# A change to a kernel

A Trainium2 kernel in Tile for eight cores. Each change is traced through the code before it is run; then its result is given, and at the end why.

## The reference

~~~python
import math
import jax, jax.numpy as jnp
from jax import lax
import numpy as np
D_MODEL = 1024
BATCH = 1
SEQ = 512
DEPTH = 1
DEC_BATCH = 1
DEC_SEQ = 1024
PAST_LEN = 128
MIX_WIDTH = D_MODEL
HEAD_DIM = 64
N_HEADS = 8
N_KV = 2
GROUP = N_HEADS // N_KV
ATTN_WIDTH = N_HEADS * HEAD_DIM
CONV_CH = MIX_WIDTH - ATTN_WIDTH
CONV_K = 31
WINDOW = 128
BLOCK = 128
N_BUCKETS = 32
MAX_DISTANCE = 128
D_FF = 2816
FFN_CONV_K = 3
PROJ_WIDTH = ATTN_WIDTH + 2 * N_KV * HEAD_DIM + 2 * CONV_CH
EPS = 1e-6
NEG = -1e30
kernel_name = "hybrid_bidir_window_gqa_conformer_convffn"
def _rmsnorm(x, g):
    x32 = x.astype(jnp.float32)
    y = x32 * lax.rsqrt(jnp.mean(x32 * x32, axis=-1, keepdims=True) + EPS)
    return (y * g.astype(jnp.float32)).astype(x.dtype)
def _layernorm(x, g, b):
    x32 = x.astype(jnp.float32)
    mu = jnp.mean(x32, axis=-1, keepdims=True)
    xc = x32 - mu
    y = xc * lax.rsqrt(jnp.mean(xc * xc, axis=-1, keepdims=True) + EPS)
    return (y * g.astype(jnp.float32) + b.astype(jnp.float32)).astype(x.dtype)
def _dwconv(x, w, b):
    k = w.shape[0]
    pad = (k - 1) // 2
    y = lax.conv_general_dilated(
        x, w[:, None, :].astype(x.dtype), window_strides=(1,), padding=[(pad, pad)],
        dimension_numbers=("NWC", "WIO", "NWC"), feature_group_count=x.shape[-1])
    return y + b.astype(x.dtype)
def _t5_buckets(rel):
    nb = N_BUCKETS // 2
    ret = (rel > 0).astype(jnp.int32) * nb
    n = jnp.abs(rel)
    max_exact = nb // 2
    nf = jnp.maximum(n, 1).astype(jnp.float32)
    large = max_exact + (jnp.log(nf / max_exact) / math.log(MAX_DISTANCE / max_exact)
                         * (nb - max_exact)).astype(jnp.int32)
    large = jnp.minimum(large, nb - 1)
    return ret + jnp.where(n < max_exact, n, large)
def _band_bias(rel_bias):
    qi = jnp.arange(BLOCK, dtype=jnp.int32)[:, None]
    kj = jnp.arange(3 * BLOCK, dtype=jnp.int32)[None, :] - BLOCK
    rel = kj - qi
    vals = rel_bias.astype(jnp.float32)[_t5_buckets(rel)]
    vals = jnp.transpose(vals, (2, 0, 1)).reshape(N_KV, GROUP, BLOCK, 3 * BLOCK)
    band = jnp.abs(rel) <= WINDOW
    return vals, band
def _band_blocks(t, nb):
    b = t.shape[0]
    tp = jnp.pad(t, ((0, 0), (BLOCK, BLOCK), (0, 0), (0, 0))).reshape(b, nb + 2, BLOCK, N_KV, HEAD_DIM)
    return jnp.concatenate([tp[:, :-2], tp[:, 1:-1], tp[:, 2:]], axis=2)
def _window_attn(q, k, v, bias, band, sink):
    b, s, _ = q.shape
    nb = s // BLOCK
    qb = q.reshape(b, nb, BLOCK, N_KV, GROUP, HEAD_DIM)
    kb = _band_blocks(k.reshape(b, s, N_KV, HEAD_DIM), nb)
    vb = _band_blocks(v.reshape(b, s, N_KV, HEAD_DIM), nb)
    kpos = jnp.arange(nb)[:, None] * BLOCK + jnp.arange(3 * BLOCK)[None, :] - BLOCK
    kvalid = (kpos >= 0) & (kpos < s)
    mask = band[None] & kvalid[:, None, :]
    sc = jnp.einsum("bnqhgd,bnkhd->bnhgqk", qb, kb,
                    preferred_element_type=jnp.float32) * (HEAD_DIM ** -0.5)
    sc = sc + bias[None, None]
    sc = jnp.where(mask[None, :, None, None], sc, NEG)
    sk = sink.astype(jnp.float32).reshape(N_KV, GROUP, 1, 1)
    m = jnp.maximum(jnp.max(sc, axis=-1, keepdims=True), sk)
    p = jnp.exp(sc - m)
    denom = jnp.sum(p, axis=-1, keepdims=True) + jnp.exp(sk - m)
    p = (p / denom).astype(v.dtype)
    o = jnp.einsum("bnhgqk,bnkhd->bnqhgd", p, vb)
    return o.reshape(b, s, ATTN_WIDTH)
def _trunk(x, bias, band, norm_attn_g, w_in, attn_sink, conv_dw_w, conv_dw_b, conv_ln_g,
           conv_ln_b, w_out, norm_ffn_g, w_up, ffn_dw_w, ffn_dw_b, w_down, norm_final_g):
    kv_w = N_KV * HEAD_DIM
    for l in range(DEPTH):
        h = _rmsnorm(x, norm_attn_g[l])
        z = h @ w_in[l]
        q = z[..., :ATTN_WIDTH]
        k = z[..., ATTN_WIDTH:ATTN_WIDTH + kv_w]
        v = z[..., ATTN_WIDTH + kv_w:ATTN_WIDTH + 2 * kv_w]
        c0 = ATTN_WIDTH + 2 * kv_w
        ca = z[..., c0:c0 + CONV_CH]
        cb = z[..., c0 + CONV_CH:]
        a_out = _window_attn(q, k, v, bias, band, attn_sink[l])
        c = ca * jax.nn.sigmoid(cb)
        c = _dwconv(c, conv_dw_w[l], conv_dw_b[l])
        c = jax.nn.silu(_layernorm(c, conv_ln_g[l], conv_ln_b[l]))
        x = x + jnp.concatenate([a_out, c], axis=-1) @ w_out[l]
        h = _rmsnorm(x, norm_ffn_g[l])
        u = _dwconv(h @ w_up[l], ffn_dw_w[l], ffn_dw_b[l])
        x = x + (jax.nn.silu(u[..., :D_FF]) * u[..., D_FF:]) @ w_down[l]
    return _rmsnorm(x, norm_final_g)
def setup_float32(seed: int = 0) -> dict:
    key = jax.random.key(0)
    ks = jax.random.split(key, 20)
    f32 = jnp.float32
    nrm = lambda k, shape, scale: jax.random.normal(k, shape, f32) * scale
    return {
        "x_prompt": nrm(ks[0], (BATCH, SEQ, D_MODEL), 1.0),
        "x_sample": nrm(ks[1], (DEC_BATCH, DEC_SEQ, D_MODEL), 1.0),
        "rel_bias": nrm(ks[2], (N_BUCKETS, N_HEADS), 0.5),
        "norm_attn_g": 1.0 + nrm(ks[3], (DEPTH, D_MODEL), 0.02),
        "w_in": nrm(ks[4], (DEPTH, D_MODEL, PROJ_WIDTH), D_MODEL ** -0.5),
        "attn_sink": nrm(ks[5], (DEPTH, N_HEADS), 0.5),
        "conv_dw_w": nrm(ks[6], (DEPTH, CONV_K, CONV_CH), CONV_K ** -0.5),
        "conv_dw_b": nrm(ks[7], (DEPTH, CONV_CH), 0.02),
        "conv_ln_g": 1.0 + nrm(ks[8], (DEPTH, CONV_CH), 0.02),
        "conv_ln_b": nrm(ks[9], (DEPTH, CONV_CH), 0.02),
        "w_out": nrm(ks[10], (DEPTH, MIX_WIDTH, D_MODEL), MIX_WIDTH ** -0.5),
        "norm_ffn_g": 1.0 + nrm(ks[11], (DEPTH, D_MODEL), 0.02),
        "w_up": nrm(ks[12], (DEPTH, D_MODEL, 2 * D_FF), D_MODEL ** -0.5),
        "ffn_dw_w": nrm(ks[13], (DEPTH, FFN_CONV_K, 2 * D_FF), FFN_CONV_K ** -0.5),
        "ffn_dw_b": nrm(ks[14], (DEPTH, 2 * D_FF), 0.02),
        "w_down": nrm(ks[15], (DEPTH, D_FF, D_MODEL), D_FF ** -0.5),
        "norm_final_g": 1.0 + nrm(ks[16], (D_MODEL,), 0.02),
    }
def reference_float32(x_prompt, x_sample, rel_bias, norm_attn_g, w_in, attn_sink, conv_dw_w, conv_dw_b,
              conv_ln_g, conv_ln_b, w_out, norm_ffn_g, w_up, ffn_dw_w, ffn_dw_b, w_down,
              norm_final_g):
    bias, band = _band_bias(rel_bias)
    y_prompt = _trunk(x_prompt, bias, band, norm_attn_g, w_in, attn_sink, conv_dw_w, conv_dw_b,
                      conv_ln_g, conv_ln_b, w_out, norm_ffn_g, w_up, ffn_dw_w, ffn_dw_b, w_down,
                      norm_final_g)
    y_sample = _trunk(x_sample, bias, band, norm_attn_g, w_in, attn_sink, conv_dw_w, conv_dw_b,
                      conv_ln_g, conv_ln_b, w_out, norm_ffn_g, w_up, ffn_dw_w, ffn_dw_b, w_down,
                      norm_final_g)
    return (y_prompt, y_sample)
_drawn_inputs = setup_float32
def setup_float32(seed=0):
    import zlib
    import numpy as np
    out = dict(_drawn_inputs(seed))
    spreads = {}
    factors = {'norm_attn_g': 5.847,
     'attn_sink': 8.0,
     'conv_dw_b': 13.579,
     'conv_ln_g': 20.672,
     'conv_ln_b': 20.55,
     'norm_ffn_g': 10.892,
     'ffn_dw_b': 11.234,
     'norm_final_g': 23.557}
    for name, (base, spread) in spreads.items():
        noise = np.random.default_rng([zlib.crc32(name.encode()), seed]).standard_normal(out[name].shape)
        drawn = base * np.exp(spread * noise) if base else spread * noise
        out[name] = __import__('jax').numpy.asarray(drawn.astype(out[name].dtype))
    for name, factor in factors.items():
        out[name] = (out[name] * factor).astype(out[name].dtype)
    return out
def setup_inputs():
    return {k: jnp.asarray(v).astype(jnp.bfloat16) for k, v in setup_float32(0).items()}
def reference(**inputs):
    out = reference_float32(**{k: v.astype(jnp.float32) for k, v in inputs.items()})
    return jax.tree.map(lambda v: v.astype(jnp.bfloat16), out)
~~~

## The kernel

This version passes the check below.

~~~python
import math
import numpy as np
import ml_dtypes
import concourse.bass as bass
import concourse.tile as tile
from concourse import mybir
from concourse.libnrt import PhysicalAddress, logical_to_physical_core_id
from concourse.replica_groups import get_dma_mask_from_physical
F32 = mybir.dt.float32
BF = mybir.dt.bfloat16
ALU = mybir.AluOpType
ACTF = mybir.ActivationFunctionType
AX = mybir.AxisListType
ENG = mybir.EngineType
NB = ml_dtypes.bfloat16
D = 1024
NCORE = 8
OWN = 192
HALO = 129
WIN = OWN + 2 * HALO
NT = 4
TR = [128, 128, 128, WIN - 384]
NQ = OWN + 2
DFF = 2816
NF = DFF // 128
EPS = 1e-6
NEG = -1e30
SEQ_EDGES = (0, 512, 1536)
NSEG = 198
PIECES = ((0, 64), (64, 64), (128, 32), (160, 32))
def input_shard_spec():
    return {}
def _seq(tok):
    tok = np.asarray(tok)
    return (tok >= 0).astype(int) + (tok >= 512).astype(int) + (tok >= 1536).astype(int)
def _buckets(rel):
    nb = 16
    ret = (rel > 0).astype(np.int32) * nb
    n = np.abs(rel)
    me = nb // 2
    nf = np.maximum(n, 1).astype(np.float32)
    large = me + (
        np.log(nf / np.float32(me)) / np.float32(math.log(128 / me)) * np.float32(nb - me)
    ).astype(np.int32)
    large = np.minimum(large, nb - 1)
    return ret + np.where(n < me, n, large)
def _tables():
    t = {}
    ident = np.eye(128, dtype=np.float32)
    rev = ident[:, ::-1]
    m32 = (np.arange(128)[:, None] % 32 == np.arange(32)[None, :]).astype(np.float32)
    t["cst"] = np.concatenate([ident, rev, m32], 1).astype(NB)
    p = np.arange(128)
    t["pair"] = np.concatenate([p[:, None] % n == p[None, :] % n for n in (64, 32)], 1).astype(np.float32)
    rel = np.arange(512) - 255
    oh = np.zeros((33, 512), np.float32)
    oh[_buckets(rel), np.arange(512)] = 1.0
    oh[32] = np.where(np.abs(rel) <= 128, 0.0, NEG)
    t["oh"] = oh.astype(NB)
    sel = np.zeros((31, 4, 8), np.float32)
    for k in range(31):
        sel[k, k % 4, k // 4] = 0.5
    t["sel"] = sel.reshape(31, 32).astype(NB)
    am = np.zeros((NCORE, 128, 706), np.float32)
    cm = np.zeros((NCORE, 256 + NSEG), np.float32)
    for r in range(NCORE):
        a, b = OWN * r, OWN * r + 128
        p = np.arange(128)
        q1 = _seq(a - 1 + 127 - p)[:, None]
        k1 = _seq(a - 129 + np.arange(384))[None, :]
        q2 = _seq(a + 127 + 65 - p[:66])[:, None]
        k2 = _seq(a - 1 + np.arange(322))[None, :]
        am[r, :, :384] = np.where(q1 == k1, 0.0, NEG)
        am[r, :66, 384:] = np.where(q2 == k2, 0.0, NEG)
        cm[r, :160] = _seq(a - 16 + np.arange(160)) == _seq(a)
        cm[r, 160:256] = _seq(b - 15 + np.arange(96)) == _seq(b)
        for s in range(3):
            ref = _seq(a) if s < 2 else _seq(b)
            cm[r, 256 + 66 * s : 256 + 66 * s + 66] = _seq(a - 1 + 64 * s + np.arange(66)) == ref
    t["am"] = am.astype(NB)
    t["cm"] = cm.astype(NB)
    t["z"] = np.zeros((128, D), np.float32).astype(NB)
    return t
def _pieces(r):
    out = []
    w = 0
    while w < WIN:
        g = OWN * r - HALO + w
        end = min(WIN, (w // 128 + 1) * 128)
        if g < 0:
            src, row, n = 2, 0, -g
        elif g < 512:
            src, row, n = 0, g, 512 - g
        elif g < 1536:
            src, row, n = 1, g - 512, 1536 - g
        else:
            src, row, n = 2, 0, WIN
        n = min(n, end - w)
        out.append((w // 128, w % 128, n, src, row))
        w += n
    return out
def send_to_rank0(tc, cc, sem, gat, y):
    for arm in tc.SwitchCoreId([ENG.Pool], n=256):
        r = arm.logical % NCORE
        base = arm.logical - r
        phys = [logical_to_physical_core_id(base + i, arm.node_id_4) for i in range(NCORE)]
        if r:
            to = PhysicalAddress.from_phys(phys[0], node_id=arm.node_id_4)
            mask = get_dma_mask_from_physical(phys[r], phys[0])
            cc.remote_dma(gat[r], y, remote_sem=sem, pid=to.pnc, routing_id=to.rid, dma_engine_mask=mask)
        else:
            total = sum(bin(get_dma_mask_from_physical(phys[i], phys[0])).count("1") for i in range(1, NCORE))
            cc.wait_inc(sem, total, acquire=[gat[:]])
def kernel(tc, ins, outs):
    nc = tc.nc
    V, S, G, T, SY = nc.vector, nc.scalar, nc.gpsimd, nc.tensor, nc.sync
    tab = {k: nc.inline_tensor(v, name=f"tab_{k}") for k, v in _tables().items()}
    w_in, w_out, w_up, w_dn = ins["w_in"], ins["w_out"], ins["w_up"], ins["w_down"]
    with (
        tc.sbuf_pool(name="wts", bufs=1) as wp,
        tc.sbuf_pool(name="cst", bufs=1) as cp,
        tc.sbuf_pool(name="act", bufs=1) as ap_,
        tc.sbuf_pool(name="wup", bufs=5) as up_,
        tc.psum_pool(name="ps", bufs=1) as pp,
        tc.tile_pool(name="dr", bufs=1, space=bass.MemoryType.DRAM) as dp,
    ):
        def mm_tile(shape, dt=F32, name="mm"):
            return pp.tile(shape, dt, tag="mm", bufs=4, name=name)
        def s_tile(shape, name="s"):
            return pp.tile(shape, F32, tag="s", bufs=4, name=name)
        sq_done = []
        def rsqrt(dst, src, scale=1.0):
            n = src.shape[0]
            sq_done[:] = [S.activation(dst, src, ACTF.Sqrt, scale=scale, bias=epst[0:n, :])]
            V.reciprocal(dst, dst)
        gat = [nc.dram_tensor(f"gat{i}", (NCORE, 128, n * D // 128), BF) for i, (t0, n) in enumerate(PIECES)]
        xt = [ap_.tile([128, D], BF, name=f"xt{t}") for t in range(NT)]
        am = ap_.tile([128, 706], BF, name="am")
        cmk = cp.tile([128, 256 + NSEG], BF, name="cmk")
        rows1 = cp.tile([8, 128], BF, name="rows1")
        cst = cp.tile([128, 288], BF, name="cst")
        ident, rev, m32 = cst[:, 0:128], cst[:, 128:256], cst[:, 256:288]
        epst = cp.tile([128, 1], F32, name="epst")
        V.memset(epst[:], EPS)
        epst2 = cp.tile([128, 1], F32, name="epst2")
        half = cp.tile([128, 1], F32, name="half")
        V.memset(half[:], -0.5)
        rb = cp.tile([33, 8], BF, name="rb")
        V.memset(rb[:], 1.0)
        oh = cp.tile([33, 512], BF, name="oh")
        G.dma_start(out=rb[0:32, :], in_=ins["rel_bias"][:, :])
        G.dma_start(out=oh[:], in_=tab["oh"][:, :])
        srcs = [ins["x_prompt"], ins["x_sample"]]
        def load_x(e, tt):
            for arm in tc.SwitchCoreId([ENG.SP, ENG.Activation], n=256):
                for t, p0, n, src, row in _pieces(arm.logical % 8):
                    if t == tt:
                        s = tab["z"][0:n, :] if src == 2 else srcs[src][0, row : row + n, :]
                        e.dma_start(out=xt[t][p0 : p0 + n, :], in_=s)
        with tc.manual_schedule(engines={ENG.Activation}):
            S.dma_start(out=cst[:], in_=tab["cst"][:, :])
            S.dma_start(out=rows1[:], in_=ins["norm_attn_g"][0].rearrange("(m p) -> m p", p=128))
            load_x(S, 2)
            load_x(S, 3)
            S.activation(epst2[:], epst[:], ACTF.Sqrt)
        cw = cp.tile([31, 512], BF, name="cw")
        G.dma_start(out=cw[:], in_=ins["conv_dw_w"][0])
        sel = cp.tile([31, 32], BF, name="sel")
        G.dma_start(out=sel[:], in_=tab["sel"][:, :])
        snk = cp.tile([128, 8], BF, name="snk")
        G.dma_start(out=snk[:], in_=ins["attn_sink"][0:1, :].to_broadcast([128, 8]))
        rows = cp.tile([88, 3, 128], BF, name="rows")
        G.dma_start(out=rows[8:16, 0, :], in_=ins["norm_ffn_g"][0].rearrange("(m p) -> m p", p=128))
        G.dma_start(out=rows[16:20, 0, :], in_=ins["conv_dw_b"][0].rearrange("(m p) -> m p", p=128))
        G.dma_start(out=rows[20:24, 0, :], in_=ins["conv_ln_g"][0].rearrange("(m p) -> m p", p=128))
        G.dma_start(out=rows[24:28, 0, :], in_=ins["conv_ln_b"][0].rearrange("(m p) -> m p", p=128))
        G.dma_start(out=rows[0:8, 0, :], in_=ins["norm_ffn_g"][0].rearrange("(m p) -> m p", p=128))
        G.dma_start(out=rows[0:88, 1, :], in_=ins["ffn_dw_w"][0, 0:2].rearrange("k (m p) -> (k m) p", p=128))
        G.dma_start(out=rows[0:44, 2, :], in_=ins["ffn_dw_w"][0, 2].rearrange("(m p) -> m p", p=128))
        G.dma_start(out=rows[44:88, 2, :], in_=ins["ffn_dw_b"][0].rearrange("(m p) -> m p", p=128))
        wi = wp.tile([128, 8, 1792], BF, name="wi", offset=0)
        wo = wp.tile([128, 8, D], BF, name="wo", offset=28672)
        wd = wp.tile([128, NF, D], BF, name="wd", offset=0)
        wi_src = w_in[0].rearrange("(k p) n -> p k n", p=128)
        wo_src = w_out[0].rearrange("(m p) n -> p m n", p=128)
        wu = []
        wu_src = w_up[0].rearrange("(k p) (h n) -> p k h n", p=128, h=2)
        wd_src = w_dn[0].rearrange("(f p) n -> p f n", p=128)
        bm1 = ap_.tile([128, 8, 384], BF, name="bm1")
        bm2 = ap_.tile([128, 8, 322], BF, name="bm2")
        c2 = ap_.tile([128, 1028], BF, name="c2")
        V.memset(c2[:, 1024:1028], 0.0)
        X4 = ap_.tile([128, 4, 1024], BF, name="X4", tag="X4")
        def load_wi(k0, k1, c0, c1):
            SY.dma_start(out=wi[:, k0:k1, c0:c1], in_=wi_src[:, k0:k1, c0:c1])
        def load_shifts():
            for j in range(4):
                for s in range(4):
                    (SY, G)[s % 2].dma_start(out=X4[32 * s : 32 * s + 32, j, :], in_=c2[32 * j : 32 * j + 32, s : s + 1024])
        def load_rest():
            for i in range(NF // 2):
                wt = up_.tile([128, 8, 2, 256], BF, name="wu")
                for h in range(2):
                    SY.dma_start(out=wt[:, :, h, :], in_=wu_src[:, :, h, 256 * i : 256 * i + 256])
                wu.append(wt)
            for f0, f1 in ((0, 7), (7, 14), (14, 22)):
                SY.dma_start(out=wd[:, f0:f1, :], in_=wd_src[:, f0:f1, :])
            SY.dma_start(out=pairf[:], in_=tab["pair"][:, :])
            for h in range(2):
                SY.dma_start(out=gfB[64 * h : 64 * h + 64, :], in_=ins["norm_final_g"][512 * h : 512 * h + 512].unsqueeze(0).to_broadcast([64, 512]))
            for h in range(4):
                SY.dma_start(out=gfC[32 * h : 32 * h + 32, :], in_=ins["norm_final_g"][256 * h : 256 * h + 256].unsqueeze(0).to_broadcast([32, 256]))
        gfB = cp.tile([128, 512], BF, name="gfB")
        gfC = cp.tile([128, 256], BF, name="gfC")
        pairf = cp.tile([128, 256], F32, name="pairf")
        sched = tc.manual_schedule(engines={ENG.SP})
        sched.__enter__()
        load_x(SY, 1)
        load_x(SY, 0)
        load_wi(0, 4, 0, 512)
        load_wi(4, 8, 0, 512)
        onesf = cp.tile([128, 128], F32, name="onesf")
        V.memset(onesf[:], 1.0)
        o1024 = cp.tile([128, 128], BF, name="o1024")
        V.memset(o1024[:], 1.0 / 1024)
        o512 = cp.tile([128, 128], BF, name="o512")
        V.memset(o512[:], 1.0 / 512)
        wz = cp.tile([128, 512], BF, name="wz")
        V.memset(wz[:], 0.0)
        wps = s_tile([128, 512], name="wps")
        for i in range(8):
            T.matmul(wps[:], lhsT=wz[:, 0:128], rhs=wz[:], start=True, stop=True)
        g1 = cp.tile([128, 8], F32, name="g1")
        tg = mm_tile([128, 8], BF, name="tg")
        T.transpose(tg[:], rows1[:], ident[0:8, 0:8])
        V.tensor_copy(g1[:], tg[:])
        pT = mm_tile([8, 512], name="pT")
        T.matmul(pT[:], lhsT=rb[:], rhs=oh[:], start=True, stop=True)
        tb = cp.tile([8, 512], BF, name="tb")
        V.tensor_copy(tb[:], pT[:])
        tbd = dp.tile([8, 512], BF, name="tbd")
        full = tbd[:, :]
        SY.dma_start(out=tbd[:, :], in_=tb[:])
        load_wi(0, 8, 512, 768)
        load_wi(0, 8, 1280, 1536)
        SY.dma_start(out=bm1[:], in_=bass.AP(tensor=full.tensor, offset=full.offset, ap=[[1, 128], [512, 8], [1, 384]]))
        load_wi(0, 8, 768, 1024)
        for arm in tc.SwitchCoreId([ENG.SP], n=256):
            SY.dma_start(out=am[:], in_=tab["am"][arm.logical % 8])
            SY.dma_start(out=cmk[:], in_=tab["cm"][arm.logical % 8 : arm.logical % 8 + 1, :].to_broadcast([128, 256 + NSEG]))
        load_wi(0, 8, 1536, 1792)
        load_wi(0, 8, 1024, 1280)
        SY.dma_start(out=bm2[0:66], in_=bass.AP(tensor=full.tensor, offset=full.offset + 62, ap=[[1, 66], [512, 8], [1, 322]]))
        SY.dma_start(out=wo[:, 0:4, :], in_=wo_src[:, 0:4, :])
        ss = ap_.tile([128, NT], F32, name="ss")
        junk = ap_.tile([128, D], BF, name="junk")
        junk2 = ap_.tile([128, D], BF, name="junk2", tag="brev")
        V.memset(ss[:], 1.0)
        hT = ap_.tile([128, 8, WIN], BF, name="hT")
        for t in (1, 2, 0, 3):
            n = TR[t]
            if t == 1:
                V.tensor_tensor_reduce(junk2[0:n, :], xt[t][0:n, :], xt[t][0:n, :], scale=1.0, scalar=0.0, op0=ALU.mult, op1=ALU.add, accum_out=ss[0:n, t : t + 1])
            else:
                S.activation(junk[0:n, :], xt[t][0:n, :], ACTF.Square, accum_out=ss[0:n, t : t + 1])
            pt = mm_tile([128, 8, 128], BF, name="xT")
            for k in range(8):
                T.transpose(pt[:, k, 0:n], xt[t][0:n, 128 * k : 128 * k + 128], ident[0:n, 0:n])
            V.tensor_tensor(
                hT[:, :, 128 * t : 128 * t + n], pt[:, :, 0:n],
                g1[:].unsqueeze(2).to_broadcast([128, 8, n]), ALU.mult,
            )
        rs1 = ap_.tile([128, NT], F32, name="rs1")
        rsqrt(rs1[:], ss[:], 1.0 / D)
        rsB = ap_.tile([128, WIN], F32, name="rsB")
        pr = s_tile([128, WIN], name="pr")
        dg = ap_.tile([128, NT, 128], F32, name="dg")
        for t in range(NT):
            n = TR[t]
            V.tensor_scalar(dg[0:n, t, 0:n], ident[0:n, 0:n], rs1[0:n, t : t + 1], None, ALU.mult)
            T.matmul(pr[:, 128 * t : 128 * t + n], lhsT=onesf[0:n, :], rhs=dg[0:n, t, 0:n], start=True, stop=True)
        V.tensor_copy(rsB[:], pr[:])
        W4 = ap_.tile([128, 128, 32], BF, name="W4")
        wv = mm_tile([128, 128], name="wv")
        for s in range(4):
            for g in range(16):
                T.matmul(wv[32 * s : 32 * s + 32, 8 * g : 8 * g + 8], lhsT=cw[0:31, 32 * g : 32 * g + 32], rhs=sel[:, 8 * s : 8 * s + 8], start=True, stop=True)
        wvs = cp.tile([128, 128], BF, name="wvs")
        V.tensor_copy(wvs[:], wv[:])
        for i in range(4):
            G.tensor_tensor(
                W4[:, 32 * i : 32 * i + 32],
                wvs[:, 32 * i : 32 * i + 32].unsqueeze(2).to_broadcast([128, 32, 32]),
                m32.unsqueeze(1).to_broadcast([128, 32, 32]),
                ALU.mult,
            )
        qT = ap_.tile([128, 4, NQ], BF, name="qT")
        def back(t, n):
            return bass.AP(tensor=t.tensor, offset=t.offset + n - 1, ap=[list(t.ap[0]), [-1, n]])
        pqs = []
        for g in range(4):
            pq = mm_tile([128, NQ], name="pq")
            pqs.append(pq)
            for k in range(8):
                for v in range(2):
                    c = 256 * v + 64 * g
                    T.matmul(pq[64 * v : 64 * v + 64, :], lhsT=wi[:, k, c : c + 64], rhs=hT[:, k, 128 : 128 + NQ], start=k == 0, stop=k == 7)
        for g in range(4):
            pq = pqs[g]
            V.scalar_tensor_tensor(back(qT[:, g, :], NQ), pq[:], 0.125, rsB[:, 128 : 128 + NQ], ALU.mult, ALU.mult)
        kT = ap_.tile([128, WIN], BF, name="kT")
        pk = mm_tile([128, WIN], name="pk")
        for k in range(8):
            T.matmul(pk[:], lhsT=wi[:, k, 512:640], rhs=hT[:, k, :], start=k == 0, stop=k == 7)
        kT_done = V.tensor_tensor(kT[:], pk[:], rsB[:], ALU.mult)
        vs = ap_.tile([128, NT, 128], BF, name="vs")
        for t in range(NT):
            n = TR[t]
            pv = mm_tile([128, 128], name="pv")
            for k in range(8):
                T.matmul(pv[0:n, :], lhsT=hT[:, k, 128 * t : 128 * t + n], rhs=wi[:, k, 640:768], start=k == 0, stop=k == 7)
            S.activation(vs[0:n, t, :], pv[0:n, :], ACTF.Copy, scale=rs1[0:n, t : t + 1])
        vec = cp.tile([128, 28], F32, name="vec")
        fw = cp.tile([128, 2, 88], F32, name="fw")
        tv = mm_tile([128, 3, 88], BF, name="tv")
        for i, n in ((0, 28), (1, 88), (2, 88)):
            T.transpose(tv[:, i, 0:n], rows[0:n, i, :], ident[0:n, 0:n])
        V.tensor_copy(vec[:], tv[:, 0, 0:28])
        V.tensor_copy(fw[:], tv[:, 1:3, :])
        g2, cvb, lng, lnb = vec[:, 8:16], vec[:, 16:20], vec[:, 20:24], vec[:, 24:28]
        snkn = cp.tile([128, 8], F32, name="snkn")
        with tc.issue_after(kT_done.ins):
            V.tensor_scalar(snkn[:], snk[:], -1.0, None, ALU.mult)
            V.tensor_tensor(bm1[:], bm1[:], am[:, 0:384].unsqueeze(1).to_broadcast([128, 8, 384]), ALU.add)
        G.tensor_tensor(bm2[0:66], bm2[0:66], am[0:66, 384:706].unsqueeze(1).to_broadcast([66, 8, 322]), ALU.add)
        mixT = ap_.tile([128, 8, NQ], BF, name="mixT")
        nm = [ap_.tile([128, 8], F32, name=f"nm{i}") for i in range(2)]
        sm = [ap_.tile([128, 8], F32, name=f"sm{i}") for i in range(2)]
        es = [ap_.tile([128, 8], F32, name=f"es{i}") for i in range(2)]
        units = ((128, 66, 0, 384, bm1), (66, 0, 128, 322, bm2))
        Ps = {}
        def scores(u, g):
            nq, j0, k0, nk, bm = units[u]
            pss = [s_tile([128, 512]) for _ in range(2)]
            for v in range(2):
                T.matmul(pss[v][0:nq, 0:nk], lhsT=qT[64 * v : 64 * v + 64, g, j0 : j0 + nq], rhs=kT[64 * v : 64 * v + 64, k0 : k0 + nk], start=True, stop=True)
            for v in range(2):
                h = 4 * v + g
                sr = ap_.tile([128, 384], F32, name="sr", bufs=4)
                V.tensor_tensor_reduce(
                    sr[0:nq, 0:nk], pss[v][0:nq, 0:nk], bm[0:nq, h, 0:nk], scale=-1.0, scalar=snkn[0:nq, h : h + 1],
                    op0=ALU.add, op1=ALU.min, accum_out=nm[u][0:nq, h : h + 1],
                )
                P = ap_.tile([128, 384], BF, name="P", bufs=10)
                S.activation(P[0:nq, 0:nk], sr[0:nq, 0:nk], ACTF.Exp, scale=-1.0, bias=nm[u][0:nq, h : h + 1], accum_out=sm[u][0:nq, h : h + 1])
                Ps[u, h] = P
        es1_done = []
        def denominators(u):
            nq = units[u][0]
            V.tensor_tensor(es[u][0:nq, :], nm[u][0:nq, :], snkn[0:nq, :], ALU.subtract)
            es1_done[:] = [S.activation(es[u][0:nq, :], es[u][0:nq, :], ACTF.Exp)]
            V.tensor_tensor(sm[u][0:nq, :], sm[u][0:nq, :], es[u][0:nq, :], ALU.add)
            V.reciprocal(sm[u][0:nq, :], sm[u][0:nq, :])
        PTs = {}
        def transposes(u, g):
            nq, j0, k0, nk, bm = units[u]
            pt = mm_tile([128, 3, 2, 128], BF, name="ptp")
            PT = ap_.tile([128, 3, 2, 128], BF, name="PT", bufs=4)
            for v in range(2):
                for c in range(3):
                    kc = min(128, nk - 128 * c)
                    T.transpose(pt[0:kc, c, v, 0:nq], Ps[u, 4 * v + g][0:nq, 128 * c : 128 * c + kc], ident[0:nq, 0:nq])
            if g % 2 == 0:
                V.tensor_copy(PT[:, 0:2, :, 0:nq], pt[:, 0:2, :, 0:nq])
                V.tensor_copy(PT[0:kc, 2, :, 0:nq], pt[0:kc, 2, :, 0:nq])
            else:
                S.copy(PT[:, 0:2, :, 0:nq], pt[:, 0:2, :, 0:nq])
                S.copy(PT[0:kc, 2, :, 0:nq], pt[0:kc, 2, :, 0:nq])
            PTs[u, g] = PT
        def values(u):
            nq, j0, k0, nk, bm = units[u]
            po = mm_tile([128, 8, 64], name="po")
            for g in range(4):
                for v in range(2):
                    h = 4 * v + g
                    for c in range(3):
                        kc = min(128, nk - 128 * c)
                        T.matmul(po[0:nq, h, :], lhsT=PTs[u, g][0:kc, c, v, 0:nq], rhs=vs[0:kc, k0 // 128 + c, 64 * v : 64 * v + 64], start=c == 0, stop=c == 2)
            o = ap_.tile([128, 8, 64], BF, name="o", bufs=2)
            V.tensor_tensor(o[0:nq], po[0:nq], sm[u][0:nq, :].unsqueeze(2).to_broadcast([nq, 8, 64]), ALU.mult)
            pm_ = mm_tile([128, 4, 128], name="pmx")
            for m in range(4):
                T.matmul(pm_[:, m, 0:nq], lhsT=o[0:nq, 2 * m : 2 * m + 2, :].rearrange("p a d -> p (a d)"), rhs=rev[0:nq, 128 - nq : 128], start=True, stop=True)
            q0 = 0 if u == 0 else 128
            S.copy(mixT[:, 0:4, q0 : q0 + nq], pm_[:, :, 0:nq])
        C0 = 113
        def glu(ct):
            pcb = mm_tile([128, 225], name="pcb")
            for k in range(8):
                T.matmul(pcb[:], lhsT=wi[:, k, 1280 + 128 * ct : 1408 + 128 * ct], rhs=hT[:, k, C0 : C0 + 225], start=k == 0, stop=k == 7)
            pca = mm_tile([128, 225], name="pca")
            for k in range(8):
                T.matmul(pca[:], lhsT=wi[:, k, 768 + 128 * ct : 896 + 128 * ct], rhs=hT[:, k, C0 : C0 + 225], start=k == 0, stop=k == 7)
            cb = ap_.tile([128, 225], BF, name="cb", bufs=2)
            V.tensor_tensor(cb[:], pcb[:], rsB[:, C0 : C0 + 225], ALU.mult)
            S.activation(cb[:], cb[:], ACTF.Tanh, scale=0.5)
            ca = ap_.tile([128, 225], BF, name="ca", bufs=2)
            V.tensor_tensor(ca[:], pca[:], rsB[:, C0 : C0 + 225], ALU.mult)
            cg = ap_.tile([128, 225], BF, name="cg", bufs=2)
            V.scalar_tensor_tensor(cg[:], cb[:], 1.0, ca[:], ALU.add, ALU.mult)
            G.tensor_tensor(c2[:, 256 * ct : 256 * ct + 160], cg[:, 0:160], cmk[:, 0:160], ALU.mult)
            G.tensor_tensor(c2[:, 256 * ct + 160 : 256 * ct + 256], cg[:, 129:225], cmk[:, 160:256], ALU.mult)
        cT = ap_.tile([128, 4, NQ], BF, name="cT")
        def conv(ct):
            pc = mm_tile([128, NQ], name="pc")
            for lo, n, x0 in ((0, 129, 0), (129, 65, 160)):
                for i in range(8):
                    for j in range(4):
                        g = 4 * ct + j
                        T.matmul(pc[32 * j : 32 * j + 32, lo : lo + n], lhsT=W4[:, 8 * g + i, :], rhs=X4[:, j, 256 * ct + x0 + 4 * i : 256 * ct + x0 + 4 * i + n], start=i == 0, stop=i == 7)
            S.activation(cT[:, ct, :], pc[:], ACTF.Identity, bias=cvb[:, ct : ct + 1])
        glu(0)
        scores(0, 0)
        glu(1)
        scores(0, 1)
        glu(2)
        scores(0, 2)
        glu(3)
        load_shifts()
        SY.dma_start(out=wo[:, 4:8, :], in_=wo_src[:, 4:8, :])
        load_rest()
        sched.__exit__(None, None, None)
        scores(0, 3)
        denominators(0)
        for g in range(4):
            transposes(0, g)
        values(0)
        for g in range(4):
            scores(1, g)
        for ct in range(4):
            conv(ct)
        pm = s_tile([128, NQ], name="pm")
        for ct in range(4):
            T.matmul(pm[:], lhsT=o512[:], rhs=cT[:, ct, :], start=ct == 0, stop=ct == 3)
        xc = ap_.tile([128, 4, NQ], F32, name="xc", tag="brev")
        V.tensor_tensor(xc[:], cT[:], pm[:].unsqueeze(1).to_broadcast([128, 4, NQ]), ALU.subtract)
        sq = ap_.tile([128, 4, NQ], BF, name="sq")
        S.activation(sq[:], xc[:], ACTF.Square)
        pvv = s_tile([128, NQ], name="pvv")
        for ct in range(4):
            T.matmul(pvv[:], lhsT=o512[:], rhs=sq[:, ct, :], start=ct == 0, stop=ct == 3)
        denominators(1)
        with tc.issue_after(es1_done[0].ins):
            S.activation(epst2[:], epst[:], ACTF.Sqrt)
        for g in range(4):
            transposes(1, g)
        values(1)
        rl = ap_.tile([128, NQ], F32, name="rl")
        rsqrt(rl[:], pvv[:])
        with tc.issue_after(sq_done[0].ins):
            S.activation(epst2[:], epst[:], ACTF.Silu)
        for ct in range(4):
            yc = ap_.tile([128, NQ], BF, name="yc", bufs=2)
            V.tensor_tensor(yc[:], xc[:, ct, :], rl[:], ALU.mult)
            ln_done = S.activation(mixT[:, 4 + ct, :], yc[:], ACTF.Silu, scale=lng[:, ct : ct + 1], bias=lnb[:, ct : ct + 1])
        x2T = ap_.tile([128, 8, NQ], BF, name="x2T")
        q2 = ap_.tile([128, 8, NQ], BF, name="q2")
        rs2 = ap_.tile([128, NQ], F32, name="rs2")
        rsM = ap_.tile([128, 3, 66], F32, name="rsM")
        h2 = ap_.tile([128, 8, 3, 66], BF, name="h2")
        def segs(t, s0, ns):
            return bass.AP(tensor=t.tensor, offset=t.offset + 64 * s0, ap=[list(t.ap[0]), [64, ns], [1, 66]])
        halves = ((0, 130, 0, 2), (130, NQ, 2, 1))
        pyA = [s_tile([128, 2, 256], name="py") for _ in range(4)]
        pyB = [mm_tile([128, 4, 128], name="pyb") for _ in range(2)]
        pys = ([t[:, i, 0:130] for t in pyA for i in range(2)], [t[:, i, 0:64] for t in pyB for i in range(4)])
        def out_attn(c, k):
            lo, hi, s0, ns = halves[c]
            py = pys[c][k]
            first = k % (2 if c == 0 else 4) == 0
            if c == 0:
                T.matmul(py[:, 0:128], lhsT=xt[1][:, 128 * k : 128 * k + 128], rhs=ident, start=first, stop=False, skip_group_check=True)
                T.matmul(py[:, 128:130], lhsT=xt[2][0:66, 128 * k : 128 * k + 128], rhs=ident[0:66, 0:2], start=False, stop=False, skip_group_check=True)
            else:
                T.matmul(py, lhsT=xt[2][0:66, 128 * k : 128 * k + 128], rhs=ident[0:66, 2:66], start=first, stop=False, skip_group_check=True)
            for m in range(4):
                T.matmul(py, lhsT=wo[:, m, 128 * k : 128 * k + 128], rhs=mixT[:, m, lo:hi], start=False, stop=False, skip_group_check=True)
        def out_conv(c, k):
            lo, hi, s0, ns = halves[c]
            py = pys[c][k]
            for m in range(4, 8):
                T.matmul(py, lhsT=wo[:, m, 128 * k : 128 * k + 128], rhs=mixT[:, m, lo:hi], start=False, stop=m == 7, skip_group_check=True)
            nb = (2, 4)[c]
            if k % nb == nb - 1:
                k0 = k + 1 - nb
                src = (pyA, pyB)[c][k // nb][:, :, 0 : hi - lo]
                S.activation(q2[:, k0 : k + 1, lo:hi], src, ACTF.Square)
                V.tensor_copy(x2T[:, k0 : k + 1, lo:hi], src)
        def ffn_norm(c):
            lo, hi, s0, ns = halves[c]
            pms = mm_tile([128, 130], name="pms")
            for k in range(8):
                T.matmul(pms[:, 0 : hi - lo], lhsT=o1024[:], rhs=q2[:, k, lo:hi], start=k == 0, stop=k == 7)
            rsqrt(rs2[:, lo:hi], pms[:, 0 : hi - lo])
            V.tensor_tensor(rsM[:, s0 : s0 + ns], segs(rs2[:], s0, ns), cmk[:, 256 + 66 * s0 : 256 + 66 * (s0 + ns)].rearrange("p (s t) -> p s t", t=66), ALU.mult)
            for k in range(8):
                V.scalar_tensor_tensor(h2[:, k, s0 : s0 + ns], segs(x2T[:, k, :], s0, ns), g2[:, k : k + 1], rsM[:, s0 : s0 + ns], ALU.mult, ALU.mult)
        for k in range(8):
            out_attn(0, k)
        with tc.issue_after(ln_done.ins):
            S.activation(epst2[:], epst[:], ACTF.Sqrt)
        for k in range(8):
            out_conv(0, k)
        for kb in range(2):
            for k in range(4 * kb, 4 * kb + 4):
                out_attn(1, k)
            for k in range(4 * kb, 4 * kb + 4):
                out_conv(1, k)
        ffn_norm(0)
        ffn_norm(1)
        with tc.issue_after(sq_done[0].ins):
            S.activation(epst2[:], epst[:], ACTF.Silu)
        aT = ap_.tile([128, NF, OWN], BF, name="aT", tag="X4")
        def up(fs):
            pus = {(f, h): (mm_tile, s_tile)[h]([128, 3, 66], name="pu") for f in fs for h in range(2)}
            for s0, s1 in ((0, 2), (2, 3)) if len(fs) > 1 else ((0, 3),):
                for k in range(8):
                    for (f, h), pu in pus.items():
                        c0 = 128 * (f % 2)
                        T.matmul(pu[:, s0:s1], lhsT=wu[f // 2][:, k, h, c0 : c0 + 128], rhs=h2[:, k, s0:s1], start=k == 0, stop=k == 7)
            for f in fs:
                us = []
                for h in range(2):
                    pu = pus[f, h]
                    m = 22 * h + f
                    u = ap_.tile([128, 3, 64], BF, name=f"u{h}", bufs=6)
                    S.activation(u[:], pu[:, :, 1:65], ACTF.Identity, scale=fw[:, 0, 44 + m : 45 + m], bias=fw[:, 1, 44 + m : 45 + m])
                    V.scalar_tensor_tensor(u[:], pu[:, :, 0:64], fw[:, 0, m : m + 1], u[:], ALU.mult, ALU.add)
                    V.scalar_tensor_tensor(u[:], pu[:, :, 2:66], fw[:, 1, m : m + 1], u[:], ALU.mult, ALU.add)
                    us.append(u)
                S.activation(us[0][:], us[0][:], ACTF.Silu)
                G.tensor_tensor(aT[:, f, :].rearrange("p (s t) -> p s t", s=3), us[0][:], us[1][:], ALU.mult)
        up((0, 1, 2))
        for f in range(3, NF):
            up((f,))
        o0, o1 = outs[0][0], outs[1][0]
        def rows_of(out, row, nr, n, c0, w):
            full = out[:, :]
            return bass.AP(tensor=full.tensor, offset=full.offset + row * D + c0, ap=[[OWN * D, nr], [D, n], [1, w]])
        with tc.collective(replica_groups=[list(range(NCORE))], shared_outs=[g[:] for g in gat], sems=len(PIECES)) as cc:
            cc.wait_entry_barrier(synchronizes=[g[:] for g in gat])
            for c, (t0, n) in enumerate(PIECES):
                nd = 128 // n
                w = D // nd
                last = c == len(PIECES) - 1
                pd = s_tile([128, 512], name="pd")
                for f in range(NF):
                    for h in range(nd):
                        T.matmul(pd[n * h : n * h + n, 0:w], lhsT=aT[:, f, t0 : t0 + n], rhs=wd[:, f, w * h : w * h + w], start=f == 0, stop=f == NF - 1)
                        if f == 0:
                            for k in range(w // 128):
                                T.matmul(pd[n * h : n * h + n, 128 * k : 128 * k + 128], lhsT=x2T[:, h * (w // 128) + k, 1 + t0 : 1 + t0 + n], rhs=ident, start=False, stop=False)
                sB = ap_.tile([128, 1], F32, name="sB", bufs=4)
                S.activation(junk[:, 0:w], pd[:, 0:w], ACTF.Square, scale=1.0 / 32, accum_out=sB[:])
                psB = mm_tile([128, 1], name="psB")
                pc0 = 0 if n == 64 else 128
                T.matmul(psB[:], lhsT=pairf[:, pc0 : pc0 + 128], rhs=sB[:], start=True, stop=True)
                rB = ap_.tile([128, 1], F32, name="rB", bufs=4)
                rsqrt(rB[:], psB[:])
                y = ap_.tile([128, 512], BF, name="y", bufs=4)
                gf = gfB if n == 64 else gfC
                V.scalar_tensor_tensor(y[:, 0:w], pd[:, 0:w], rB[:], gf[:, 0:w], ALU.mult, ALU.mult)
                send_to_rank0(tc, cc, cc.sems[c], gat[c], y[:, 0:w])
                for arm in tc.SwitchCoreId([ENG.SP] + ([ENG.Activation, ENG.Pool] if last else []), n=256):
                    if arm.logical % 8 == 0:
                        es_ = [SY, S, G] if last else [SY]
                        SY.dma_start(out=gat[c][0], in_=y[:, 0:w])
                        nr = 3 if t0 < 128 else 2
                        i = 0
                        for h in range(nd):
                            src = gat[c][:, n * h : n * h + n, :]
                            es_[i % len(es_)].dma_start(out=rows_of(o1, nr * OWN + t0 - 512, 8 - nr, n, w * h, w), in_=src[nr:8])
                            es_[(i + 1) % len(es_)].dma_start(out=rows_of(o0, t0, nr, n, w * h, w), in_=src[0:nr])
                            i += 2
~~~

## The check

Each version is built for the chip and then run in the instruction-level simulator with its race detector on. The run must end, and the outputs must be finite and agree with the reference within bounds. A version can fail by a data race, a semaphore race, a deadlock, NaN or inf, wrong values, a read of memory that it has not written, or a refusal by the build. The simulator fills memory that was never written with NaN and refuses most reads of bytes that still belong to an earlier tile. Tile gives a tile its slot at its first write; tiles of one tag take their slots in the order in which the code first writes them, while other ready work may be reordered; a deadlock over slots is found when the kernel is built.

## Change 1, to the kernel above

~~~diff
--- before.py
+++ after.py
@@ -99,7 +99,7 @@
         out.append((w // 128, w % 128, n, src, row))
         w += n
     return out
-def send_to_rank0(tc, cc, sem, gat, y):
+def send_to_rank0(tc, cc, sem, gat, y, w):
     for arm in tc.SwitchCoreId([ENG.Pool], n=256):
         r = arm.logical % NCORE
         base = arm.logical - r
@@ -107,7 +107,7 @@
         if r:
             to = PhysicalAddress.from_phys(phys[0], node_id=arm.node_id_4)
             mask = get_dma_mask_from_physical(phys[r], phys[0])
-            cc.remote_dma(gat[r], y, remote_sem=sem, pid=to.pnc, routing_id=to.rid, dma_engine_mask=mask)
+            cc.remote_dma(gat[r].rearrange("n (h w) -> h n w", w=w), y, remote_sem=sem, pid=to.pnc, routing_id=to.rid, dma_engine_mask=mask)
         else:
             total = sum(bin(get_dma_mask_from_physical(phys[i], phys[0])).count("1") for i in range(1, NCORE))
             cc.wait_inc(sem, total, acquire=[gat[:]])
@@ -133,7 +133,7 @@
             n = src.shape[0]
             sq_done[:] = [S.activation(dst, src, ACTF.Sqrt, scale=scale, bias=epst[0:n, :])]
             V.reciprocal(dst, dst)
-        gat = [nc.dram_tensor(f"gat{i}", (NCORE, 128, n * D // 128), BF) for i, (t0, n) in enumerate(PIECES)]
+        gat = [nc.dram_tensor(f"gat{i}", (NCORE, n, D), BF) for i, (t0, n) in enumerate(PIECES)]
         xt = [ap_.tile([128, D], BF, name=f"xt{t}") for t in range(NT)]
         am = ap_.tile([128, 706], BF, name="am")
         cmk = cp.tile([128, 256 + NSEG], BF, name="cmk")
@@ -544,9 +544,10 @@
         for f in range(3, NF):
             up((f,))
         o0, o1 = outs[0][0], outs[1][0]
-        def rows_of(out, row, nr, n, c0, w):
+        def rows_of(out, row, nr, n):
             full = out[:, :]
-            return bass.AP(tensor=full.tensor, offset=full.offset + row * D + c0, ap=[[OWN * D, nr], [D, n], [1, w]])
+            return bass.AP(tensor=full.tensor, offset=full.offset + row * D, ap=[[OWN * D, nr], [1, n * D]])
+        sp0 = SY.partition_id() == 0
         with tc.collective(replica_groups=[list(range(NCORE))], shared_outs=[g[:] for g in gat], sems=len(PIECES)) as cc:
             cc.wait_entry_barrier(synchronizes=[g[:] for g in gat])
             for c, (t0, n) in enumerate(PIECES):
@@ -570,15 +571,9 @@
                 y = ap_.tile([128, 512], BF, name="y", bufs=4)
                 gf = gfB if n == 64 else gfC
                 V.scalar_tensor_tensor(y[:, 0:w], pd[:, 0:w], rB[:], gf[:, 0:w], ALU.mult, ALU.mult)
-                send_to_rank0(tc, cc, cc.sems[c], gat[c], y[:, 0:w])
-                for arm in tc.SwitchCoreId([ENG.SP] + ([ENG.Activation, ENG.Pool] if last else []), n=256):
-                    if arm.logical % 8 == 0:
-                        es_ = [SY, S, G] if last else [SY]
-                        SY.dma_start(out=gat[c][0], in_=y[:, 0:w])
-                        nr = 3 if t0 < 128 else 2
-                        i = 0
-                        for h in range(nd):
-                            src = gat[c][:, n * h : n * h + n, :]
-                            es_[i % len(es_)].dma_start(out=rows_of(o1, nr * OWN + t0 - 512, 8 - nr, n, w * h, w), in_=src[nr:8])
-                            es_[(i + 1) % len(es_)].dma_start(out=rows_of(o0, t0, nr, n, w * h, w), in_=src[0:nr])
-                            i += 2
+                yv = y[:, 0:w]
+                SY.dma_start(out=bass.AP(tensor=o0[:, :].tensor, offset=o0[:, :].offset + t0 * D, ap=[[w, nd], [D, n], [1, w]]), in_=yv)
+                send_to_rank0(tc, cc, cc.sems[c], gat[c], yv, w)
+                nr = 3 if t0 < 128 else 2
+                SY.dma_start(out=rows_of(o1, nr * OWN + t0 - 512, 8 - nr, n), in_=gat[c][nr:8], cond=sp0)
+                SY.dma_start(out=rows_of(o0, OWN + t0, nr - 1, n), in_=gat[c][1:nr], cond=sp0)
~~~

### Trace

1. The diff, in order.
 - `send_to_rank0` gains `w`. The remote destination changes from `gat[r]` to `gat[r].rearrange("n (h w) -> h n w", w=w)`.
 - `gat` changes from (8, 128, n*8) to (8, n, 1024), for four pieces with n = 64, 64, 32, 32.
 - `rows_of` loses `c0, w` and yields `[[OWN*D, nr], [1, n*D]]`.
 - `sp0 = SY.partition_id() == 0` is new.
 - The tail drops the SP/Activation/Pool switch, the local copy into `gat[c][0]` and the per-`h` loops. It adds one unconditional SP store of `y` into `o0`, then the send, then two SP copies out of `gat[c]` with `cond=sp0`.
 - No PSUM bank, SBUF tile, pool tag or semaphore declaration changes.

2. Does the new `gat` layout hold the right token and column? The matmul writes `pd[n * h : n * h + n, 0:w]` from `aT[:, f, t0 : t0 + n]` and `wd[:, f, w * h : w * h + w]`. Partition p = n*h + t therefore carries token t0 + t and columns w*h to w*h + w - 1.
 For piece 0, n = 64, nd = 2, w = 512. The destination view is [2, 64, 512] with steps 512, 1024, 1. Partition 0 goes to row 0, column 0; partition 63 to row 63, column 0; partition 64 to row 0, column 512; partition 127 to row 63, column 512.
 For piece 2, n = 32, nd = 4, w = 256. The view is [4, 32, 256]; partition 96 goes to row 0, column 768. The last element is 3*256 + 31*1024 + 255 = 32767, the final element of a 32*1024 rank slab. Every element is named once, and each slab holds tokens in natural row order.

3. Are the copies out of `gat` aimed at the right output rows?
 - Piece 0: nr = 3, t0 = 0. The `o1` copy starts at row 576 - 512 = 64, takes five ranks 3..7 with pitch 192, and the last run is 832..895. The `o0` copy starts at 192 with two ranks: 192..255 and 384..447.
 - Piece 1: t0 = 64. `o1` starts at 128 and ends at 128 + 768 + 63 = 959. `o0` takes 256..319 and 448..511, which ends exactly at the 512-row limit.
 - Piece 2: t0 = 128, nr = 2. `o1` starts at 384 + 128 - 512 = 0 with six ranks, last 960..991. `o0` takes one rank at 320..351.
 - Piece 3: t0 = 160. `o1` starts at 32, last 992..1023. `o0` takes 352..383.
 Each run is n*D contiguous elements: 65,536 or 32,768. The source `gat[c][nr:8]` is contiguous in rank, row, column order, so enumeration order agrees. All bounds hold.

4. Is rank 0's own share still delivered, and is the now unwritten `gat[c][0]` read? The removed line was `SY.dma_start(out=gat[c][0], in_=y[:, 0:w])`. The reads are now `gat[c][nr:8]` and `gat[c][1:nr]`; neither includes index 0. Rank 0's tokens go directly by `out=bass.AP(... offset + t0 * D, ap=[[w, nd], [D, n], [1, w]])`, giving rows 0..63, 64..127, 128..159 and 160..191. Together with step 3, `o0` has 0..191, 192..383 and 384..511, and `o1` has 0..1023, all complete. No never-written byte is read.

5. The direct store has no condition. Cores 1..7 also write rows 0..191 of `o0`. Does that overwrite rank 0's result? The kernel gathers through `cc.remote_dma` with a physical core as target, which would be needless if a plain store to `outs` reached core 0; the earlier code let only rank 0 touch `outs`, so the other cores' own outputs carry nothing that the check could need. On that reading the extra stores are harmless. The store reads `y` after `V.scalar_tensor_tensor(y...)`, which Tile orders, and `y` has `bufs=4` for four pieces, so no slot is reused.

6. Can rank 0 read `gat` before the remote data lands? `cc.wait_inc(sem, total, acquire=[gat[:]])` runs on Pool in arm 0. The SP copies come later in program order and read the same tensor, so the tracked dependency makes SP wait for Pool's acquire. The argument `gat` passed is `gat[c]`, so the acquire covers all eight slabs. On other cores the condition is false and no bytes move. The removal of the local write to `gat[c][0]` also removes an access to the shared tensor rather than adding one.

7. Does the semaphore total survive the new destination shape? `total` sums the popcounts of seven masks. The destination's slowest dimension falls from 128 to 2 or 4. The Trainium skill on DMA derives the number of data engines from the slowest dimensions of both sides, so the spread may fall. It also says that on the software path all 16 engines post the increment whatever the shape. The mask argument and `total` are unchanged, so the printed count is still governed by the mask. How a masked remote copy spreads its data is not printed. Each piece has its own `cc.sems[c]`, so increments of one piece cannot meet another piece's wait.

8. Can it hang? Pool on core 0 waits for piece 0, then 1, 2, 3. The senders' `y` depends only on local compute. SP first stores its own `y`, then waits for the announced count before its copies out of `gat`, then stores the next piece's `y`. Pool's sends do not wait on SP's copies: `y` has separate slots and reads do not conflict. No cycle arises. The dropped Activation and Pool copies of the last piece carried no wait that anything later needs.

9. Is every new operand legal? The SBUF side of both `y` transfers remains `[128, w]` with partitions in dimension 0, so the blocking sits on the DRAM side, the form the skill's DMA page recommends. All transfers are bf16 to bf16, so SP needs no cast.
 The operand shapes differ in rank: [2, 64, 512] against [128, 512], and [5, 65536] against [5, 64, 1024]. Element totals agree: 65,536 and 327,680. Whether the builder demands equal shapes is not printed; the Trainium skill does not say.
 A 65,536-element row is 128 KiB. The DMA page has long rows cut into equal pieces, and this count divides by powers of two. Descriptor counts stay far below 65,535: `y` has 128 rows of 1024 or 512 bytes.

10. Does `sp0` select the same core as `arm.logical % 8 == 0`? With eight cores numbered 0..7 both name core 0. The value is formed on SP and used only by SP's DMAs. Later `SwitchCoreId` blocks run on Pool alone, so SP enters no branch between definition and use. How `cond` lowers and completes a skipped copy's semaphore is not printed.

11. Could writes to `o0` race with each other? Direct stores cover rows below 192 and gathered copies cover 192 and up; pieces have separate t0 ranges. They are disjoint.

12. Weighing: data placement, coverage, acquire order and slots all close. The riskiest access is the remote write through the `h n w` view, closed by step 2's index map and by `wait_inc(... acquire=[gat[:]])`. What remains is a possible refusal over unequal operand shapes or `cond`, and less likely an engine-spread surprise in the remote copy. The forecast is that the version passes.

Verdict before the run: it passes the check (chance of passing: 70 in 100).

### Result

The version passed the check.

## Why change 1 passed

A near version produced NaN or inf:

~~~text
concourse.bass_interp.WorkerFailure: Worker process crashed during simulation: 2 (exit code 1), 3 (exit code 1), 4 (exit code 1), 5 (exit code 1), 6 (exit code 1), 7 (exit code 1), 8 (exit code 1)
Worker 2 raised bass_rust.NonfiniteError: gat0 has 327680 nan elements, 100%
(The other workers' errors are in this exception's `raised`, and on stderr.)
~~~

From that version to this one:

~~~diff
--- before.py
+++ after.py
@@ -548,4 +548,5 @@
             full = out[:, :]
             return bass.AP(tensor=full.tensor, offset=full.offset + row * D, ap=[[OWN * D, nr], [1, n * D]])
+        sp0 = SY.partition_id() == 0
         with tc.collective(replica_groups=[list(range(NCORE))], shared_outs=[g[:] for g in gat], sems=len(PIECES)) as cc:
             cc.wait_entry_barrier(synchronizes=[g[:] for g in gat])
@@ -575,4 +576,4 @@
                 send_to_rank0(tc, cc, cc.sems[c], gat[c], yv, w)
                 nr = 3 if t0 < 128 else 2
-                SY.dma_start(out=rows_of(o1, nr * OWN + t0 - 512, 8 - nr, n), in_=gat[c][nr:8])
-                (S if last else SY).dma_start(out=rows_of(o0, OWN + t0, nr - 1, n), in_=gat[c][1:nr])
+                SY.dma_start(out=rows_of(o1, nr * OWN + t0 - 512, 8 - nr, n), in_=gat[c][nr:8], cond=sp0)
+                SY.dma_start(out=rows_of(o0, OWN + t0, nr - 1, n), in_=gat[c][1:nr], cond=sp0)
~~~

The riskiest place is the pair of copies out of `gat[c]`. They no longer stand under `if arm.logical % 8 == 0`, yet the gathered data exists on one core only: `cc.remote_dma(gat[r]...)` sends every share to `phys[0]`, and no printed line writes the `gat` of cores 1 to 7. The replacement guard is `sp0 = SY.partition_id() == 0`, passed as `cond=sp0` on both copies.

The near version lacks that condition. Seven workers, 2 to 8, crashed, and worker 2 reported `gat0 has 327680 nan elements, 100%`. The first unconditional copy reads `gat[0][3:8]`, which is 5 * 64 * 1024 = 327680 elements, so the message names that source. Worker 1 is not listed; it is likely the core that owns the gather.

On rank 0 the copies wait for the announced count, because they access `gat`, named in `acquire=`, and indices `nr:8` and `1:nr` avoid the unwritten slab 0. The direct store of `yv` supplies rank 0's rows.

The rule comes from the message and the check: the simulator fills memory that was never written with NaN, so every core that reads it needs a writer or a guard.

On a chip. No chip run of this version is shown, and a pass in the simulator leaves that open.

The trace in hindsight. The forecast was right. Step 6 decided it with "On other cores the condition is false and no bytes move", though it did not ask who writes `gat` there.

Step 6 is false in "runs on Pool in arm 0" and "SP wait for Pool's acquire": `cc.wait_inc` here executes nothing; later accesses of `gat` wait for the count themselves. Step 8 is false in "Pool on core 0 waits for piece 0, then 1, 2, 3": Pool is not held.

The row ranges and the element totals recount correctly. Step 5's view of the other cores' outputs was a guess; the pass settles it for this check. Steps 7, 9 and 10 left engine spread, unequal shapes and the lowering of `cond` open; the pass settles them for the build and simulator only.

To carry over. When a per-core branch around reads of a gathered buffer is replaced, check for every core whether anything writes that core's copy, and whether a condition still keeps the cores without data from reading it.
